# A change to a kernel

A Trainium2 kernel in Tile. Each change is traced through the code before it is run; then its result is given, and at the end why.

## The inputs

From the reference program:

~~~python
D_MODEL = 1024
BATCH = 1
SEQ = 1024
DEPTH = 1
CHUNK = 64
Q_BLOCK = 128
HEAD_DIM = 64
FOX_HEADS = 8
SB_HEADS = 8
FOX_WIDTH = FOX_HEADS * HEAD_DIM
SB_WIDTH = SB_HEADS * HEAD_DIM
MIX_WIDTH = FOX_WIDTH + SB_WIDTH
IN_SPLITS = (FOX_WIDTH, FOX_WIDTH, FOX_WIDTH, FOX_WIDTH, FOX_HEADS,
             SB_WIDTH, SB_WIDTH, SB_WIDTH, SB_WIDTH)
IN_WIDTH = 4 * FOX_WIDTH + FOX_HEADS + 4 * SB_WIDTH
DEEPNORM_ALPHA = (2.0 * DEPTH) ** 0.25
DEEPNORM_BETA = (8.0 * DEPTH) ** -0.25
LN_EPS = 1e-5
kernel_name = "hybrid_fox_stickbreaking_deepnorm_adaln"
_drawn_inputs = setup_inputs
def setup_inputs(seed: int = 0) -> dict:
    key = jax.random.key(seed)
    ks = jax.random.split(key, 16)
    x = jax.random.normal(ks[0], (BATCH, SEQ, D_MODEL), jnp.float32)
    c = jax.random.normal(ks[1], (BATCH, D_MODEL), jnp.float32)
    w_ada = jax.random.normal(ks[2], (DEPTH, D_MODEL, 3 * D_MODEL), jnp.float32) * (0.5 * D_MODEL ** -0.5)
    b_ada = 0.02 * jax.random.normal(ks[3], (DEPTH, 3 * D_MODEL), jnp.float32)
    col_scale = []
    for idx, w in enumerate(IN_SPLITS):
        is_value = idx in (2, 6)
        col_scale.append(jnp.full((w,), DEEPNORM_BETA if is_value else 1.0, jnp.float32))
    col_scale = jnp.concatenate(col_scale)
    w_in = jax.random.normal(ks[4], (DEPTH, D_MODEL, IN_WIDTH), jnp.float32) * (D_MODEL ** -0.5) * col_scale
    b_f = 2.0 + 0.5 * jax.random.normal(ks[5], (DEPTH, FOX_HEADS), jnp.float32)
    w_out = jax.random.normal(ks[6], (DEPTH, MIX_WIDTH, D_MODEL), jnp.float32) * (MIX_WIDTH ** -0.5) * DEEPNORM_BETA
    ln_g = 1.0 + 0.02 * jax.random.normal(ks[7], (DEPTH, D_MODEL), jnp.float32)
    ln_b = 0.02 * jax.random.normal(ks[8], (DEPTH, D_MODEL), jnp.float32)
    return {"x": x, "c": c, "w_ada": w_ada, "b_ada": b_ada, "w_in": w_in, "b_f": b_f,
            "w_out": w_out, "ln_g": ln_g, "ln_b": ln_b}
def setup_inputs(seed=0):
    import zlib
    import numpy as np
    out = dict(_drawn_inputs(seed))
    spreads = {}
    factors = {'b_ada': 8.0, 'b_f': 64.0, 'ln_g': 8.19, 'ln_b': 8.56}
    for name, (base, spread) in spreads.items():
        noise = np.random.default_rng([zlib.crc32(name.encode()), seed]).standard_normal(out[name].shape)
        drawn = base * np.exp(spread * noise) if base else spread * noise
        out[name] = __import__('jax').numpy.asarray(drawn.astype(out[name].dtype))
    for name, factor in factors.items():
        out[name] = (out[name] * factor).astype(out[name].dtype)
    return out
~~~

## The kernel

This version passes the check below.

~~~python
from contextlib import ExitStack
import concourse.bass as bass
import concourse.tile as tile
from concourse import mybir
from concourse.masks import make_identity
from concourse._compat import with_exitstack
F32 = mybir.dt.float32
F32R = mybir.dt.float32r
AF = mybir.ActivationFunctionType
ALU = mybir.AluOpType
P = 128
SEQ = 1024
D = 1024
NB = 8
NPAIR = 8
HD = 64
EPS = 1e-5
ALPHA = 2.0 ** 0.25
SCALE = HD ** -0.5
MASKED = -1.0e30
BIG = 3.0e38
@with_exitstack
def tile_hybrid_layer(
    ctx: ExitStack,
    tc: tile.TileContext,
    x: bass.AP,
    c_t: bass.AP,
    b_ss: bass.AP,
    b_gate: bass.AP,
    w_ss: bass.AP,
    w_gate: bass.AP,
    w_qkg: bass.AP,
    w_v0: bass.AP,
    w_v: bass.AP,
    b_f: bass.AP,
    w_out: bass.AP,
    ln_g: bass.AP,
    ln_b: bass.AP,
    out: bass.AP,
):
    nc = tc.nc
    cp = ctx.enter_context(tc.tile_pool(name="const", bufs=1))
    sb = ctx.enter_context(tc.tile_pool(name="sb", bufs=1))
    ps = ctx.enter_context(tc.tile_pool(name="ps", bufs=1, space=bass.MemoryType.PSUM))
    dr = ctx.enter_context(tc.tile_pool(name="dr", bufs=1, space=bass.MemoryType.DRAM))
    def big(tag, bufs, name, dt=F32, shape=None):
        return sb.tile(shape or [P, 1024], dt, tag=tag, bufs=bufs, name=name)
    def att_tile(name, dt=F32):
        return big("att", 5, name, dt)
    def pt_tile(which, name, dt=F32R, shape=None):
        return big("pth" if which == 0 else "ptl", 3, name, dt, shape)
    def acc_tile(name):
        return ps.tile([P, 512], F32, tag="acc", bufs=2, name=name)
    def t_tile(name):
        return ps.tile([P, 512], F32, tag="T", bufs=2, name=name)
    def s_tile(name):
        return ps.tile([P, 2, 512], F32, tag="S", bufs=2, name=name)
    ident = cp.tile([P, P], F32, tag="ident", name="ident")
    make_identity(nc, ident)
    tri = cp.tile([P, P], F32, tag="tri", name="tri")
    nc.gpsimd.memset(tri, 1.0)
    nc.gpsimd.affine_select(out=tri, in_=tri, pattern=[[1, P]], base=0,
                            channel_multiplier=-1, compare_op=ALU.is_ge, fill=0.0)
    ones = cp.tile([P, P], F32, tag="ones", name="ones")
    nc.gpsimd.memset(ones, 1.0)
    mhalf = cp.tile([P, 1], F32, tag="mhalf", name="mhalf")
    nc.gpsimd.memset(mhalf, -0.5)
    y_dr = dr.tile([NPAIR, P, SEQ], F32, tag="y_dr", name="y_dr")
    f_dr = dr.tile([8, SEQ], F32, tag="f_dr", name="f_dr")
    def load_w(key, src, n):
        r = sb.tile([P, 528], F32, tag="wraw", bufs=2, name=f"wr_{key}")
        nc.sync.dma_start(r[:, :n], src)
        return r
    def split_w(key, r, n):
        hi = sb.tile([P, 528], F32R, tag="whi", bufs=5, name=f"wh_{key}")
        lo = sb.tile([P, 528], F32R, tag="wlo", bufs=5, name=f"wl_{key}")
        nc.gpsimd.tensor_scalar(hi[:, :n], r[:, :n], 1.0, 1.0, op0=ALU.mult, op1=ALU.mult)
        nc.gpsimd.tensor_tensor(lo[:, :n], r[:, :n], hi.bitcast(F32)[:, :n], op=ALU.subtract)
        return hi, lo
    def fetch_half(p, m, h):
        r = load_w(f"{p}_{m}_{h}", w_qkg[p, m, h], 512)
        return split_w(f"{p}_{m}_{h}", r, 512)
    def fetch_m(p, m):
        return [fetch_half(p, m, h) for h in range(2)]
    wss_sb = []
    def load_ss(kb):
        t = sb.tile([P, NB, 256], F32, tag="v", bufs=3, name=f"wss_{kb}")
        nc.sync.dma_start(t, w_ss[kb])
        wss_sb.append(t)
    c_sb = cp.tile([P, NB], F32, tag="c_sb", name="c_sb")
    nc.sync.dma_start(c_sb, c_t)
    load_ss(0)
    xt = []
    def load_x(t):
        xi = att_tile(f"x_{t}") if t < 5 else pt_tile(0, f"x_{t}", F32)
        nc.sync.dma_start(xi, x[t * P:(t + 1) * P, :])
        xt.append(xi)
    for t in range(4):
        load_x(t)
    bss_sb = cp.tile([P, NB, 2], F32, tag="bss", name="bss_sb")
    nc.sync.dma_start(bss_sb, b_ss)
    M0 = (2, 0, 1)
    tiles0 = {m: [fetch_half(0, m, 0)] for m in M0[:2]}
    for t in range(4, NB):
        load_x(t)
    tiles0[1] = [fetch_half(0, 1, 0)]
    load_ss(1)
    load_ss(2)
    bf_sb = cp.tile([P, 8], F32, tag="bf", name="bf_sb")
    nc.sync.dma_start(bf_sb, b_f.to_broadcast([P, 8]))
    cm = cp.tile([P, NB], F32, tag="cm", name="cm")
    sc = cp.tile([P, NB], F32, tag="sc", name="sc")
    nc.scalar.activation(cm, c_sb, AF.Tanh, scale=0.5)
    nc.vector.scalar_tensor_tensor(sc, cm, 1.0, c_sb, op0=ALU.add, op1=ALU.mult)
    nc.vector.tensor_scalar(sc, sc, 0.5, None, op0=ALU.mult)
    def ln_stats(src, name):
        st = sb.tile([P, 2, 6], F32, tag="st", bufs=3, name=f"st_{name}")
        nc.vector.bn_stats(st[:, 0, :], src[:, 0:512])
        nc.vector.bn_stats(st[:, 1, :], src[:, 512:1024])
        mv = sb.tile([P, 2], F32, tag="mv", bufs=3, name=f"mv_{name}")
        nc.vector.bn_aggr(mv, st)
        rs = sb.tile([P, 2], F32, tag="rs", bufs=3, name=f"rs_{name}")
        nc.vector.tensor_scalar_add(rs[:, 0:1], mv[:, 1:2], EPS)
        nc.gpsimd.tensor_tensor(rs[:, 0:1], rs[:, 0:1], mhalf, op=ALU.pow)
        return mv, rs
    u_hi = [big(f"u{kb}", 1, f"uh_{kb}", F32R) for kb in range(NB)]
    u_lo = [big(f"v{kb}", 1, f"ul_{kb}", F32R) for kb in range(NB)]
    modc = cp.tile([P, NB, 2], F32, tag="modc", name="modc")
    def norm_x(t):
        mv, rs = ln_stats(xt[t], f"a{t}")
        nc.gpsimd.tensor_scalar(rs[:, 1:2], mv[:, 0:1], rs[:, 0:1], -1.0, op0=ALU.mult, op1=ALU.mult)
        nc.scalar.activation(xt[t], xt[t], AF.Identity, scale=rs[:, 0:1], bias=rs[:, 1:2])
    def mod_columns(kb):
        w = wss_sb[kb]
        mp = t_tile(f"mp_{kb}")
        if kb == 0:
            for s in range(2):
                for kt in range(NB):
                    nc.tensor.matmul(mp[:, s:s + 1], w[:, kt, s * P:(s + 1) * P], sc[:, kt:kt + 1],
                                     start=(kt == 0), stop=(kt == NB - 1))
        else:
            acc = sb.tile([P, 256], F32, tag="tm", bufs=2, name=f"macc_{kb}")
            nc.vector.tensor_scalar(acc, w[:, 0, :], sc[:, 0:1], None, op0=ALU.mult)
            for kt in range(1, NB):
                nc.vector.scalar_tensor_tensor(acc, w[:, kt, :], sc[:, kt:kt + 1], acc,
                                               op0=ALU.mult, op1=ALU.add)
            for s in range(2):
                nc.tensor.matmul(mp[:, s:s + 1], acc[:, s * P:(s + 1) * P], ones[:, 0:1],
                                 start=True, stop=True)
        nc.vector.tensor_tensor(modc[:, kb, :], mp[:, 0:2], bss_sb[:, kb, :], op=ALU.add)
        nc.vector.tensor_scalar_add(modc[:, kb, 0:1], modc[:, kb, 0:1], 1.0)
    u32 = {}
    def u_half(kb, h):
        if h == 0:
            u32[kb] = big("k", 3, f"u32_{kb}")
        s = slice(h * 512, h * 512 + 512)
        tp = t_tile(f"xT_{kb}_{h}")
        for j in range(4):
            nc.tensor.transpose(tp[:, j * P:(j + 1) * P], xt[4 * h + j][:, kb * P:(kb + 1) * P], ident)
        nc.scalar.activation(u32[kb][:, s], tp, AF.Identity,
                             scale=modc[:, kb, 0:1], bias=modc[:, kb, 1:2])
        nc.scalar.copy(u_hi[kb][:, s], u32[kb][:, s])
        eng = nc.vector if h == 0 or kb < 2 else nc.gpsimd
        eng.tensor_tensor(u_lo[kb][:, s], u32[kb][:, s], u_hi[kb].bitcast(F32)[:, s], op=ALU.subtract)
    def evac_q(p, ch, acc, qst):
        s = slice(ch * 512, ch * 512 + 512)
        for h in range(2):
            r = slice(h * HD, h * HD + HD)
            o = slice((1 - h) * HD, (1 - h) * HD + HD)
            nc.scalar.activation(qst[h][r, s], acc[r, :], AF.Copy, scale=SCALE)
            nc.vector.scalar_tensor_tensor(qst[h][o, s], acc[r, :], SCALE, qst[h].bitcast(F32)[r, s],
                                           op0=ALU.mult, op1=ALU.subtract)
    def evac_k(p, ch, acc, kst, klo):
        s = slice(ch * 512, ch * 512 + 512)
        for h in range(2):
            r = slice(h * HD, h * HD + HD)
            o = slice((1 - h) * HD, (1 - h) * HD + HD)
            nc.scalar.copy(kst[h][r, s], acc[r, :])
            kf = kst[h].bitcast(F32)
            nc.sync.dma_start(kf[o, s], kf[r, s])
            nc.vector.tensor_tensor(klo[r, s], acc[r, :], kf[r, s], op=ALU.subtract)
    def evac_g(p, ch, acc, sg):
        s = slice(ch * 512, ch * 512 + 512)
        e = sb.tile([P, 512], F32, tag="ge", bufs=1, name=f"ge_{p}_{ch}")
        nc.scalar.activation(e, acc, AF.Tanh, scale=0.5)
        nc.vector.scalar_tensor_tensor(sg[:, s], e, 1.0, acc, op0=ALU.add, op1=ALU.mult)
    def m_step(acc, tiles, kt, ch):
        hi, lo = tiles[kt // 4]
        c = slice((kt % 4) * P, (kt % 4) * P + P)
        s = slice(ch * 512, ch * 512 + 512)
        nc.tensor.matmul(acc, hi[:, c], u_hi[kt][:, s], start=(kt == 0), stop=False)
        nc.tensor.matmul(acc, hi[:, c], u_lo[kt][:, s], start=False, stop=False)
        nc.tensor.matmul(acc, lo[:, c], u_hi[kt][:, s], start=False, stop=(kt == NB - 1))
    qst, kst, klo, sgt, vt = {}, {}, {}, {}, {}
    def make_q(p):
        qst[p] = [big("q", 3, f"q_{p}_{h}", F32R) for h in range(2)]
    def make_k(p):
        kst[p] = [big("k", 3, f"k_{p}_{h}", F32R) for h in range(2)]
        klo[p] = big("kl", 2, f"kl_{p}", F32R)
    def make_g(p):
        sgt[p] = big("sg", 2, f"sg_{p}")
    def evac_m(p, m, ch, acc):
        if m == 0:
            evac_q(p, ch, acc, qst[p])
        elif m == 1:
            evac_k(p, ch, acc, kst[p], klo[p])
        else:
            evac_g(p, ch, acc, sgt[p])
    def gen_m(p, m):
        tiles = fetch_m(p, m)
        yield
        (make_q, make_k, make_g)[m](p)
        for ch in range(2):
            acc = acc_tile(f"m_{p}_{m}_{ch}")
            for kt in range(NB):
                m_step(acc, tiles, kt, ch)
                if kt == NB - 1:
                    evac_m(p, m, ch, acc)
                if kt % 2 == 1:
                    yield
    fsb = cp.tile([P, NB, 8], F32, tag="fsb", name="fsb")
    def gen_v(g):
        n = 264 if g == 0 else 256
        quarters = []
        for h in range(4):
            src = w_v0[h] if g == 0 else w_v[g - 1, h]
            quarters.append(split_w(f"v{g}_{h}", load_w(f"v{g}_{h}", src, 2 * n), 2 * n))
        yield
        for p in (2 * g, 2 * g + 1):
            vt[p] = sb.tile([P, NB, 256], F32R, tag="v", bufs=3, name=f"v_{p}")
        for t in range(NB):
            acc = acc_tile(f"v_{g}_{t}")
            ts_ = slice(t * P, (t + 1) * P)
            for kt in range(NB):
                hi, lo = quarters[kt // 2]
                s = slice((kt % 2) * n, (kt % 2) * n + n)
                nc.tensor.matmul(acc[:, :n], u_hi[kt][:, ts_], hi[:, s], start=(kt == 0), stop=False)
                nc.tensor.matmul(acc[:, :n], u_lo[kt][:, ts_], hi[:, s], start=False, stop=False)
                nc.tensor.matmul(acc[:, :n], u_hi[kt][:, ts_], lo[:, s], start=False, stop=(kt == NB - 1))
                if kt == 3:
                    yield
            for i in range(2):
                v4 = vt[2 * g + i].rearrange("p t (x c) -> p t x c", c=HD)
                a4 = acc[:, i * P:(i + 1) * P].rearrange("p (x c) -> p x c", c=HD)
                nc.scalar.copy(v4[:, t, 0::3, :], a4)
                nc.vector.tensor_tensor(v4[:, t, 1:3, :], a4, v4.bitcast(F32)[:, t, 0::3, :],
                                        op=ALU.subtract)
            if g == 0:
                nc.vector.tensor_tensor(fsb[:, t, :], acc[:, 256:264], bf_sb, op=ALU.add)
            yield
    def forget_logs():
        ff = fsb.rearrange("p t h -> p (t h)")
        ab = cp.tile([P, 64], F32, tag="fab", name="fab")
        lf = cp.tile([P, NB, 8], F32, tag="flf", name="flf")
        l2 = lf.rearrange("p t h -> p (t h)")
        pre = cp.tile([P, NB, 8], F32, tag="fpre", name="fpre")
        nc.vector.scalar_tensor_tensor(ab, ff, -1.0, ff, op0=ALU.mult, op1=ALU.max)
        nc.scalar.activation(ab, ab, AF.Exp, scale=-1.0)
        nc.scalar.activation(ab, ab, AF.Ln, bias=1.0)
        nc.vector.scalar_tensor_tensor(l2, ff, 0.0, ab, op0=ALU.min, op1=ALU.subtract)
        nc.vector.memset(pre[:, 0, :], 0.0)
        for t in range(1, NB):
            nc.vector.tensor_tensor(pre[:, t, :], pre[:, t - 1, :], lf[:, t - 1, :], op=ALU.add)
        return lf, pre
    def forget_rows(lf, pre):
        fp = s_tile("fcum")
        for t in range(NB):
            o = fp[:8, t // 4, (t % 4) * P:(t % 4) * P + P]
            nc.tensor.matmul(o, lf[:, t, :], tri, start=True, stop=False)
            nc.tensor.matmul(o, pre[:, t, :], ones, start=False, stop=True)
        fr = att_tile("frow")[:8, :]
        nc.scalar.activation(fr.rearrange("p (a b) -> p a b", a=2), fp[:8], AF.Copy, scale=-1.0)
        nc.sync.dma_start(f_dr, fr)
    fb = {}
    def load_fb(hh):
        fb[hh] = att_tile(f"fb_{hh}")
        nc.sync.dma_start(fb[hh], f_dr[hh:hh + 1, :].to_broadcast([P, SEQ]))
    st_w, st_pt = {}, {}
    def att_scores(u):
        p, h, i = u
        ke = (i + 1) * P
        ns = 1 if ke <= 512 else 2
        w = ke // ns
        r = slice(h * HD, h * HD + HD)
        qs = slice(i * P, i * P + P)
        dg = slice(ke - P, ke)
        if p < 4:
            f = fb[2 * p + h]
            nc.gpsimd.affine_select(out=f[:, dg], in_=f[:, dg], pattern=[[-1, P]], base=0,
                                    channel_multiplier=1, compare_op=ALU.is_ge, fill=MASKED)
        S = s_tile(f"S_{p}_{h}_{i}")
        for s in range(ns):
            ks = slice(s * w, s * w + w)
            nc.tensor.matmul(S[:, s, :w], qst[p][h][:, qs], kst[p][h][:, ks], start=True, stop=False)
            nc.tensor.matmul(S[:, s, :w], qst[p][h][r, qs], klo[p][r, ks], start=False, stop=True)
        v3 = lambda a: a[:, :ke].rearrange("p (a b) -> p a b", a=ns)
        if p < 4:
            a = att_tile(f"a_{p}_{h}_{i}")
            nm = sb.tile([P, 1], F32, tag="nm", bufs=4, name=f"nm_{p}_{h}_{i}")
            l = sb.tile([P, 1], F32, tag="l", bufs=4, name=f"l_{p}_{h}_{i}")
            nc.vector.tensor_tensor_reduce(out=v3(a), in0=S[:, :ns, :w], in1=v3(f),
                                           op0=ALU.add, op1=ALU.min, scale=-1.0, scalar=BIG,
                                           accum_out=nm)
            nc.scalar.activation(a[:, :ke], a[:, :ke], AF.Exp, scale=-1.0, bias=nm, accum_out=l)
            nc.vector.reciprocal(l, l)
            nc.gpsimd.tensor_scalar(a[:, :ke], a[:, :ke], l, 1.0, op0=ALU.mult, op1=ALU.mult)
            st_w[u] = a
        else:
            kp = att_tile(f"kp_{p}_{h}_{i}")
            be = att_tile(f"be_{p}_{h}_{i}")
            nc.scalar.activation(v3(kp), S[:, :ns, :w], AF.Sigmoid, scale=-1.0)
            nc.scalar.activation(v3(be), S[:, :ns, :w], AF.Sigmoid)
            for a, fill in ((kp, 1.0), (be, 0.0)):
                nc.gpsimd.affine_select(out=a[:, dg], in_=a[:, dg], pattern=[[-1, P]], base=-1,
                                        channel_multiplier=1, compare_op=ALU.is_ge, fill=fill)
            rv = kp[:, :ke][:, ::-1]
            nc.vector.tensor_tensor_scan(rv, rv, rv, initial=1.0, op0=ALU.mult, op1=ALU.min)
            nc.gpsimd.tensor_tensor(be[:, :ke - 1], be[:, :ke - 1], kp[:, 1:ke], op=ALU.mult)
            st_w[u] = be
    def att_transpose(u):
        p, h, i = u
        a = st_w.pop(u)
        j, qo = i // 2, (i % 2) * P
        for g in range((i // 4) + 1):
            n = min(4, i + 1 - 4 * g)
            if (p, h, j, g) not in st_pt:
                st_pt[p, h, j, g] = [pt_tile(x, f"pt{x}_{p}_{h}_{j}_{g}", F32R, [P, 4, 256])
                                     for x in range(2)]
            hi, lo = st_pt[p, h, j, g]
            tp = t_tile(f"T_{p}_{h}_{i}_{g}")
            for b in range(n):
                kb = 4 * g + b
                nc.tensor.transpose(tp[:, b * P:(b + 1) * P], a[:, kb * P:(kb + 1) * P], ident)
            t3 = tp[:, :n * P].rearrange("p (a b) -> p a b", a=n)
            nc.scalar.copy(hi[:, :n, qo:qo + P], t3)
            nc.vector.tensor_tensor(lo[:, :n, qo:qo + P], t3, hi.bitcast(F32)[:, :n, qo:qo + P],
                                    op=ALU.subtract)
    y_last = {}
    def att_pv(p, h, j):
        acc = acc_tile(f"pv_{p}_{h}_{j}")
        last = 2 * j + 1
        for kb in range(last + 1):
            hi, lo = st_pt[p, h, j, kb // 4]
            q0 = P if kb == last else 0
            lhs = vt[p][:, kb, h * P:(h + 1) * P]
            nc.tensor.matmul(acc[:, q0:256], lhs, hi[:, kb % 4, q0:], start=(kb == 0), stop=False)
            nc.tensor.matmul(acc[:, q0:256], lhs, lo[:, kb % 4, q0:], start=False, stop=(kb == last))
        r = slice(h * HD, h * HD + HD)
        o = slice((1 - h) * HD, (1 - h) * HD + HD)
        qs = slice(j * 256, j * 256 + 256)
        tm = sb.tile([P, 256], F32, tag="tm", bufs=2, name=f"tm_{p}_{h}_{j}")
        yt = sb.tile([P, 256], F32, tag="yt", bufs=2, name=f"yt_{p}_{h}_{j}")
        nc.scalar.copy(tm[r, :], acc[o, :256])
        nc.vector.tensor_tensor(yt[r, :], acc[r, :256], tm[r, :], op=ALU.add)
        nc.vector.scalar_tensor_tensor(yt[r, :], yt[r, :], 0.5, sgt[p][r, qs], op0=ALU.mult, op1=ALU.mult)
        nc.sync.dma_start(y_dr[p, r, qs], yt[r, :])
    def attention(units, fillers, n_fill, lag=2):
        done = [0]
        total = len(units) * 2
        def fill(step):
            want = n_fill * step // total
            while done[0] < want:
                done[0] += 1
                if next(fillers, "end") == "end":
                    return
        seen = set()
        for k in range(len(units) + lag):
            if k < len(units):
                att_scores(units[k])
            fill(2 * k + 1)
            if k >= lag:
                u = units[k - lag]
                att_transpose(u)
                fill(2 * k + 2)
                seen.add(u)
                if (u[0], u[1], u[2] ^ 1) in seen:
                    att_pv(u[0], u[1], u[2] // 2)
            else:
                fill(2 * k + 2)
        for _ in fillers:
            pass
    def chain(gens):
        for g in gens:
            yield from g
    stile = [s_tile(f"st_{m}") for m in range(2)]
    accs = {m: [stile[m][:, 0, :], stile[m][:, 1, :]] for m in range(2)}
    accs[2] = [acc_tile(f"st_2_{ch}") for ch in range(2)]
    mod_columns(0)
    for t in range(4):
        norm_x(t)
    u_half(0, 0)
    for m in M0:
        m_step(accs[m][0], tiles0[m], 0, 0)
    for t in range(4, NB):
        norm_x(t)
    u_half(0, 1)
    for m in M0:
        m_step(accs[m][1], tiles0[m], 0, 1)
    for m in M0:
        tiles0[m].append(fetch_half(0, m, 1))
    for kb in range(1, NB):
        mod_columns(kb)
        if kb + 2 < NB:
            load_ss(kb + 2)
        for h in range(2):
            u_half(kb, h)
        for m in M0:
            for ch in range(2):
                m_step(accs[m][ch], tiles0[m], kb, ch)
    make_g(0)
    make_q(0)
    make_k(0)
    for m in M0:
        for ch in range(2):
            evac_m(0, m, ch, accs[m][ch])
    for _ in gen_v(0):
        pass
    logs = forget_logs()
    for k, _ in enumerate(gen_m(1, 2)):
        if k == 4:
            forget_rows(*logs)
            load_fb(0)
            load_fb(1)
    gbc = {}
    def gen_gate():
        gbc[0] = att_tile("gate")
        nc.sync.dma_start(gbc[0], b_gate.to_broadcast([P, D]))
        yield
        for h in range(2):
            s = slice(h * 512, h * 512 + 512)
            ga = sb.tile([P, 512], F32, tag="ge", bufs=1, name=f"ga_{h}")
            for kt in range(NB):
                r = load_w(f"g{kt}_{h}", w_gate[kt, :, s], 512)
                if kt == 0:
                    nc.vector.tensor_scalar(ga, r[:, :512], sc[:, 0:1], None, op0=ALU.mult)
                else:
                    nc.vector.scalar_tensor_tensor(ga, r[:, :512], sc[:, kt:kt + 1], ga,
                                                   op0=ALU.mult, op1=ALU.add)
                yield
            gp = t_tile(f"gate_{h}")
            nc.tensor.matmul(gp, ones, ga, start=True, stop=True)
            nc.vector.tensor_tensor(gbc[0][:, s], gp, gbc[0][:, s], op=ALU.add)
            yield
    for p in range(NPAIR - 1):
        gens, n = [], 0
        if p % 2 == 1:
            gens.append(gen_v(p // 2 + 1))
            n += 17
        if 0 < p < NPAIR - 2:
            gens.append(gen_m(p + 1, 2))
            n += 9
        gens.append(gen_m(p + 1, 0))
        gens.append(gen_m(p + 1, 1))
        n += 18
        if p == 4:
            gens.append(gen_gate())
            n += 20
        units = [(p, h, i) for h in range(2) for i in reversed(range(NB))]
        attention(units, chain(gens), n)
        if p + 1 < 4:
            load_fb(2 * p + 2)
            load_fb(2 * p + 3)
    wo = []
    def load_wo():
        for pr in range(NPAIR):
            tag, bufs = (("q", 3), ("k", 3), ("kl", 2), ("v", 3))[pr % 4]
            r = big(tag, bufs, f"wor_{pr}")
            nc.sync.dma_start(r, w_out[pr * P:(pr + 1) * P, :])
            hi = big(f"u{pr}", 1, f"woh_{pr}", F32R)
            lo = big(f"v{pr}", 1, f"wol_{pr}", F32R)
            nc.gpsimd.tensor_scalar(hi, r, 1.0, 1.0, op0=ALU.mult, op1=ALU.mult)
            nc.vector.tensor_tensor(lo, r, hi.bitcast(F32), op=ALU.subtract)
            wo.append((hi, lo))
    p = NPAIR - 1
    units = [(p, h, i + d) for i in range(0, NB, 2) for h in range(2) for d in range(2)]
    attention(units, gen_m(p, 2), 20)
    load_wo()
    lgb = sb.tile([P, 2, 1024], F32, tag="v", bufs=3, name="lngb")
    nc.sync.dma_start(lgb[:, 0, :], ln_g.to_broadcast([P, D]))
    nc.sync.dma_start(lgb[:, 1, :], ln_b.to_broadcast([P, D]))
    gate = gbc[0]
    for t in range(NB):
        ts_ = slice(t * P, (t + 1) * P)
        y32 = sb.tile([P, NPAIR, P], F32, tag="q", bufs=3, name=f"y32_{t}")
        nc.sync.dma_start(y32, y_dr[:, :, ts_].rearrange("a p q -> p a q"))
        yh = pt_tile(0, f"yh_{t}", F32R, [P, NPAIR, P])
        yl = pt_tile(1, f"yl_{t}", F32R, [P, NPAIR, P])
        nc.gpsimd.tensor_scalar(yh, y32, 1.0, 1.0, op0=ALU.mult, op1=ALU.mult)
        nc.vector.tensor_tensor(yl, y32, yh.bitcast(F32), op=ALU.subtract)
        xr = big("k", 3, f"xr_{t}")
        nc.sync.dma_start(xr, x[ts_, :])
        r = att_tile(f"r_{t}")
        for h in range(2):
            s = slice(h * 512, h * 512 + 512)
            acc = acc_tile(f"o_{t}_{h}")
            for pr in range(NPAIR):
                hi, lo = wo[pr]
                nc.tensor.matmul(acc, yh[:, pr, :], hi[:, s], start=(pr == 0), stop=False)
                nc.tensor.matmul(acc, yl[:, pr, :], hi[:, s], start=False, stop=False)
                nc.tensor.matmul(acc, yh[:, pr, :], lo[:, s], start=False, stop=(pr == NPAIR - 1))
            nc.vector.tensor_tensor(r[:, s], acc, gate[:, s], op=ALU.mult)
            nc.vector.scalar_tensor_tensor(r[:, s], xr[:, s], ALPHA, r[:, s], op0=ALU.mult, op1=ALU.add)
        mv, rs = ln_stats(r, f"b{t}")
        for h in range(2):
            s = slice(h * 512, h * 512 + 512)
            nc.vector.scalar_tensor_tensor(r[:, s], r[:, s], mv[:, 0:1], lgb[:, 0, s],
                                           op0=ALU.subtract, op1=ALU.mult)
            nc.vector.scalar_tensor_tensor(r[:, s], r[:, s], rs[:, 0:1], lgb[:, 1, s],
                                           op0=ALU.mult, op1=ALU.add)
            nc.sync.dma_start(out[ts_, s], r[:, s])
_OUTS = [((1024, 1024), 'float32')]
def _layout(i):
    import numpy as np
    w_ada, b_ada, w_in, w_out = (np.asarray(i[k])[0] for k in ('w_ada', 'b_ada', 'w_in', 'w_out'))
    a = {}
    a['x'] = np.asarray(i['x'])[0]
    a['c_t'] = np.asarray(i['c']).reshape(8, 128).T
    a['b_ss'] = np.stack([b_ada[1024:2048].reshape(8, 128), b_ada[:1024].reshape(8, 128)], 2).transpose(1, 0, 2)
    a['b_gate'] = b_ada[None, 2048:]
    ss = np.stack([w_ada[:, 1024:2048], w_ada[:, :1024]], 0).reshape(2, 8, 128, 8, 128)
    a['w_ss'] = ss.transpose(3, 2, 1, 0, 4).reshape(8, 128, 8, 256)
    a['w_gate'] = w_ada[:, 2048:].reshape(8, 128, 1024)
    base = {'q': (0, 2056), 'k': (512, 2568), 'v': (1024, 3080), 'g': (1536, 3592)}
    def cols(n, p):
        o = base[n][p // 4] + (p % 4) * 128
        return w_in[:, o:o + 128]
    m = np.stack([np.stack([cols(n, p) for n in 'qkg'], 0) for p in range(8)], 0)
    a['w_qkg'] = m.reshape(8, 3, 2, 4, 128, 128).transpose(0, 1, 2, 4, 3, 5).reshape(8, 3, 2, 128, 512)
    def quarter(w):
        n = w.shape[1]
        return w.reshape(4, 2, 128, n).transpose(0, 2, 1, 3).reshape(4, 128, 2 * n)
    v = [np.concatenate([cols('v', 2 * g), cols('v', 2 * g + 1)], 1) for g in range(4)]
    a['w_v0'] = quarter(np.concatenate([v[0], w_in[:, 2048:2056]], 1))
    a['w_v'] = np.stack([quarter(w) for w in v[1:]], 0)
    a['b_f'] = np.asarray(i['b_f'])
    a['w_out'] = w_out
    a['ln_g'] = np.asarray(i['ln_g'])
    a['ln_b'] = np.asarray(i['ln_b'])
    return a
def kernel(**inputs):
    import numpy as _np
    import concourse.bacc as _bacc
    import concourse.tile as _tile
    from concourse import mybir as _mybir
    from concourse.bass_utils import run_bass_kernel_spmd as _run
    nc = _bacc.Bacc("TRN2", target_bir_lowering=False, num_devices=1)
    arrays, args = {}, []
    for name, v in _layout(inputs).items():
        a = _np.ascontiguousarray(v)
        arrays[f"in_{name}_dram"] = a
        args.append(nc.dram_tensor(f"in_{name}_dram", a.shape, _mybir.dt.from_np(a.dtype), kind="ExternalInput").ap())
    for i, (shape, dtype) in enumerate(_OUTS):
        dt = _mybir.dt.from_np(_np.dtype(dtype))
        args.append(nc.dram_tensor(f"out_{i}_dram", shape, dt, kind="ExternalOutput").ap())
    with _tile.TileContext(nc) as tc:
        tile_hybrid_layer(tc, *args)
    r = _run(nc, [arrays], core_ids=[0])
    return r.results[0]["out_0_dram"].reshape(1, 1024, 1024)
~~~

## The check

Each version is built for the chip and then run in the instruction-level simulator with its race detector on. The run must end, and the outputs must be finite and agree with the reference within bounds. A version can fail by a data race, a semaphore race, a deadlock, NaN or inf, wrong values, a read of memory that it has not written, or a refusal by the build. The simulator fills memory that was never written with NaN and refuses most reads of bytes that still belong to an earlier tile. Tile gives a tile its slot at its first write; tiles of one tag take their slots in the order in which the code first writes them, while other ready work may be reordered; a deadlock over slots is found when the kernel is built.

## Change 1, to the kernel above

~~~diff
--- before.py
+++ after.py
@@ -30,7 +30,7 @@
     w_ss: bass.AP,
     w_gate: bass.AP,
     w_qkg: bass.AP,
-    w_v0: bass.AP,
+    w_vf: bass.AP,
     w_v: bass.AP,
     b_f: bass.AP,
     w_out: bass.AP,
@@ -99,15 +99,9 @@
         load_x(t)
     bss_sb = cp.tile([P, NB, 2], F32, tag="bss", name="bss_sb")
     nc.sync.dma_start(bss_sb, b_ss)
-    M0 = (2, 0, 1)
-    tiles0 = {m: [fetch_half(0, m, 0)] for m in M0[:2]}
+    load_ss(1)
     for t in range(4, NB):
         load_x(t)
-    tiles0[1] = [fetch_half(0, 1, 0)]
-    load_ss(1)
-    load_ss(2)
-    bf_sb = cp.tile([P, 8], F32, tag="bf", name="bf_sb")
-    nc.sync.dma_start(bf_sb, b_f.to_broadcast([P, 8]))
     cm = cp.tile([P, NB], F32, tag="cm", name="cm")
     sc = cp.tile([P, NB], F32, tag="sc", name="sc")
     nc.scalar.activation(cm, c_sb, AF.Tanh, scale=0.5)
@@ -128,25 +122,29 @@
     modc = cp.tile([P, NB, 2], F32, tag="modc", name="modc")
     def norm_x(t):
         mv, rs = ln_stats(xt[t], f"a{t}")
-        nc.gpsimd.tensor_scalar(rs[:, 1:2], mv[:, 0:1], rs[:, 0:1], -1.0, op0=ALU.mult, op1=ALU.mult)
+        nc.vector.tensor_scalar(rs[:, 1:2], mv[:, 0:1], rs[:, 0:1], -1.0, op0=ALU.mult, op1=ALU.mult)
         nc.scalar.activation(xt[t], xt[t], AF.Identity, scale=rs[:, 0:1], bias=rs[:, 1:2])
     def mod_columns(kb):
         w = wss_sb[kb]
         mp = t_tile(f"mp_{kb}")
-        if kb == 0:
+        if kb < 2:
             for s in range(2):
                 for kt in range(NB):
                     nc.tensor.matmul(mp[:, s:s + 1], w[:, kt, s * P:(s + 1) * P], sc[:, kt:kt + 1],
                                      start=(kt == 0), stop=(kt == NB - 1))
         else:
-            acc = sb.tile([P, 256], F32, tag="tm", bufs=2, name=f"macc_{kb}")
-            nc.vector.tensor_scalar(acc, w[:, 0, :], sc[:, 0:1], None, op0=ALU.mult)
-            for kt in range(1, NB):
-                nc.vector.scalar_tensor_tensor(acc, w[:, kt, :], sc[:, kt:kt + 1], acc,
-                                               op0=ALU.mult, op1=ALU.add)
+            parts = [sb.tile([P, 256], F32, tag=g, bufs=2, name=f"macc_{g}_{kb}") for g in ("tm", "yt")]
+            for kt in range(NB):
+                acc = parts[kt % 2]
+                if kt < 2:
+                    nc.vector.tensor_scalar(acc, w[:, kt, :], sc[:, kt:kt + 1], None, op0=ALU.mult)
+                else:
+                    nc.vector.scalar_tensor_tensor(acc, w[:, kt, :], sc[:, kt:kt + 1], acc,
+                                                   op0=ALU.mult, op1=ALU.add)
             for s in range(2):
-                nc.tensor.matmul(mp[:, s:s + 1], acc[:, s * P:(s + 1) * P], ones[:, 0:1],
-                                 start=True, stop=True)
+                for i, acc in enumerate(parts):
+                    nc.tensor.matmul(mp[:, s:s + 1], acc[:, s * P:(s + 1) * P], ones[:, 0:1],
+                                     start=(i == 0), stop=(i == 1))
         nc.vector.tensor_tensor(modc[:, kb, :], mp[:, 0:2], bss_sb[:, kb, :], op=ALU.add)
         nc.vector.tensor_scalar_add(modc[:, kb, 0:1], modc[:, kb, 0:1], 1.0)
     u32 = {}
@@ -160,7 +158,7 @@
         nc.scalar.activation(u32[kb][:, s], tp, AF.Identity,
                              scale=modc[:, kb, 0:1], bias=modc[:, kb, 1:2])
         nc.scalar.copy(u_hi[kb][:, s], u32[kb][:, s])
-        eng = nc.vector if h == 0 or kb < 2 else nc.gpsimd
+        eng = nc.vector if h == 0 else nc.gpsimd
         eng.tensor_tensor(u_lo[kb][:, s], u32[kb][:, s], u_hi[kb].bitcast(F32)[:, s], op=ALU.subtract)
     def evac_q(p, ch, acc, qst):
         s = slice(ch * 512, ch * 512 + 512)
@@ -220,10 +218,10 @@
                     yield
     fsb = cp.tile([P, NB, 8], F32, tag="fsb", name="fsb")
     def gen_v(g):
-        n = 264 if g == 0 else 256
+        n = 264 if g == 2 else 256
         quarters = []
         for h in range(4):
-            src = w_v0[h] if g == 0 else w_v[g - 1, h]
+            src = w_vf[h] if g == 2 else w_v[g - (g > 2), h]
             quarters.append(split_w(f"v{g}_{h}", load_w(f"v{g}_{h}", src, 2 * n), 2 * n))
         yield
         for p in (2 * g, 2 * g + 1):
@@ -245,7 +243,7 @@
                 nc.scalar.copy(v4[:, t, 0::3, :], a4)
                 nc.vector.tensor_tensor(v4[:, t, 1:3, :], a4, v4.bitcast(F32)[:, t, 0::3, :],
                                         op=ALU.subtract)
-            if g == 0:
+            if g == 2:
                 nc.vector.tensor_tensor(fsb[:, t, :], acc[:, 256:264], bf_sb, op=ALU.add)
             yield
     def forget_logs():
@@ -284,8 +282,8 @@
         r = slice(h * HD, h * HD + HD)
         qs = slice(i * P, i * P + P)
         dg = slice(ke - P, ke)
-        if p < 4:
-            f = fb[2 * p + h]
+        if p >= 4:
+            f = fb[2 * (p - 4) + h]
             nc.gpsimd.affine_select(out=f[:, dg], in_=f[:, dg], pattern=[[-1, P]], base=0,
                                     channel_multiplier=1, compare_op=ALU.is_ge, fill=MASKED)
         S = s_tile(f"S_{p}_{h}_{i}")
@@ -294,7 +292,7 @@
             nc.tensor.matmul(S[:, s, :w], qst[p][h][:, qs], kst[p][h][:, ks], start=True, stop=False)
             nc.tensor.matmul(S[:, s, :w], qst[p][h][r, qs], klo[p][r, ks], start=False, stop=True)
         v3 = lambda a: a[:, :ke].rearrange("p (a b) -> p a b", a=ns)
-        if p < 4:
+        if p >= 4:
             a = att_tile(f"a_{p}_{h}_{i}")
             nm = sb.tile([P, 1], F32, tag="nm", bufs=4, name=f"nm_{p}_{h}_{i}")
             l = sb.tile([P, 1], F32, tag="l", bufs=4, name=f"l_{p}_{h}_{i}")
@@ -354,81 +352,63 @@
         nc.vector.tensor_tensor(yt[r, :], acc[r, :256], tm[r, :], op=ALU.add)
         nc.vector.scalar_tensor_tensor(yt[r, :], yt[r, :], 0.5, sgt[p][r, qs], op0=ALU.mult, op1=ALU.mult)
         nc.sync.dma_start(y_dr[p, r, qs], yt[r, :])
-    def attention(units, fillers, n_fill, lag=2):
-        done = [0]
-        total = len(units) * 2
-        def fill(step):
-            want = n_fill * step // total
-            while done[0] < want:
-                done[0] += 1
-                if next(fillers, "end") == "end":
-                    return
-        seen = set()
-        for k in range(len(units) + lag):
-            if k < len(units):
-                att_scores(units[k])
-            fill(2 * k + 1)
-            if k >= lag:
-                u = units[k - lag]
-                att_transpose(u)
-                fill(2 * k + 2)
-                seen.add(u)
-                if (u[0], u[1], u[2] ^ 1) in seen:
-                    att_pv(u[0], u[1], u[2] // 2)
-            else:
-                fill(2 * k + 2)
-        for _ in fillers:
-            pass
     def chain(gens):
         for g in gens:
             yield from g
+    M0 = (2, 0, 1)
     stile = [s_tile(f"st_{m}") for m in range(2)]
     accs = {m: [stile[m][:, 0, :], stile[m][:, 1, :]] for m in range(2)}
     accs[2] = [acc_tile(f"st_2_{ch}") for ch in range(2)]
-    mod_columns(0)
     for t in range(4):
         norm_x(t)
+    mod_columns(0)
+    tiles0 = {m: [fetch_half(0, m, 0)] for m in M0}
     u_half(0, 0)
+    mod_columns(1)
+    u_half(1, 0)
     for m in M0:
         m_step(accs[m][0], tiles0[m], 0, 0)
     for t in range(4, NB):
         norm_x(t)
     u_half(0, 1)
+    u_half(1, 1)
+    load_ss(2)
     for m in M0:
-        m_step(accs[m][1], tiles0[m], 0, 1)
+        m_step(accs[m][0], tiles0[m], 1, 0)
     for m in M0:
         tiles0[m].append(fetch_half(0, m, 1))
-    for kb in range(1, NB):
-        mod_columns(kb)
-        if kb + 2 < NB:
-            load_ss(kb + 2)
-        for h in range(2):
-            u_half(kb, h)
-        for m in M0:
-            for ch in range(2):
+    for m in M0:
+        for kb in range(2):
+            m_step(accs[m][1], tiles0[m], kb, 1)
+    for kb in range(3, NB):
+        load_ss(kb)
+    mod_columns(2)
+    for h in range(2):
+        u_half(2, h)
+    for kb in range(2, NB):
+        if kb + 1 < NB:
+            mod_columns(kb + 1)
+            for h in range(2):
+                u_half(kb + 1, h)
+        for ch in range(2):
+            for m in M0:
                 m_step(accs[m][ch], tiles0[m], kb, ch)
+    bf_sb = cp.tile([P, 8], F32, tag="bf", name="bf_sb")
+    nc.sync.dma_start(bf_sb, b_f.to_broadcast([P, 8]))
     make_g(0)
     make_q(0)
     make_k(0)
     for m in M0:
         for ch in range(2):
             evac_m(0, m, ch, accs[m][ch])
-    for _ in gen_v(0):
-        pass
-    logs = forget_logs()
-    for k, _ in enumerate(gen_m(1, 2)):
-        if k == 4:
-            forget_rows(*logs)
-            load_fb(0)
-            load_fb(1)
     gbc = {}
     def gen_gate():
-        gbc[0] = att_tile("gate")
+        gt = sb.tile([P, 2, D], F32, tag="v", bufs=3, name="gate")
+        gbc[0] = gt[:, 1, :]
         nc.sync.dma_start(gbc[0], b_gate.to_broadcast([P, D]))
-        yield
         for h in range(2):
             s = slice(h * 512, h * 512 + 512)
-            ga = sb.tile([P, 512], F32, tag="ge", bufs=1, name=f"ga_{h}")
+            ga = gt[:, 0, s]
             for kt in range(NB):
                 r = load_w(f"g{kt}_{h}", w_gate[kt, :, s], 512)
                 if kt == 0:
@@ -436,56 +416,85 @@
                 else:
                     nc.vector.scalar_tensor_tensor(ga, r[:, :512], sc[:, kt:kt + 1], ga,
                                                    op0=ALU.mult, op1=ALU.add)
-                yield
             gp = t_tile(f"gate_{h}")
             nc.tensor.matmul(gp, ones, ga, start=True, stop=True)
             nc.vector.tensor_tensor(gbc[0][:, s], gp, gbc[0][:, s], op=ALU.add)
-            yield
-    for p in range(NPAIR - 1):
-        gens, n = [], 0
-        if p % 2 == 1:
-            gens.append(gen_v(p // 2 + 1))
-            n += 17
-        if 0 < p < NPAIR - 2:
-            gens.append(gen_m(p + 1, 2))
-            n += 9
-        gens.append(gen_m(p + 1, 0))
-        gens.append(gen_m(p + 1, 1))
-        n += 18
-        if p == 4:
-            gens.append(gen_gate())
-            n += 20
-        units = [(p, h, i) for h in range(2) for i in reversed(range(NB))]
-        attention(units, chain(gens), n)
-        if p + 1 < 4:
-            load_fb(2 * p + 2)
-            load_fb(2 * p + 3)
+        yield
+    def gen_forget():
+        forget_rows(*forget_logs())
+        load_fb(0)
+        load_fb(1)
+        yield
     wo = []
     def load_wo():
         for pr in range(NPAIR):
-            tag, bufs = (("q", 3), ("k", 3), ("kl", 2), ("v", 3))[pr % 4]
+            tag, bufs = (("q", 3), ("k", 3), ("kl", 2), ("sg", 2))[pr % 4]
             r = big(tag, bufs, f"wor_{pr}")
             nc.sync.dma_start(r, w_out[pr * P:(pr + 1) * P, :])
             hi = big(f"u{pr}", 1, f"woh_{pr}", F32R)
             lo = big(f"v{pr}", 1, f"wol_{pr}", F32R)
-            nc.gpsimd.tensor_scalar(hi, r, 1.0, 1.0, op0=ALU.mult, op1=ALU.mult)
-            nc.vector.tensor_tensor(lo, r, hi.bitcast(F32), op=ALU.subtract)
+            nc.scalar.copy(hi, r)
+            eng = nc.vector if pr % 2 == 0 else nc.gpsimd
+            eng.tensor_tensor(lo, r, hi.bitcast(F32), op=ALU.subtract)
             wo.append((hi, lo))
-    p = NPAIR - 1
-    units = [(p, h, i + d) for i in range(0, NB, 2) for h in range(2) for d in range(2)]
-    attention(units, gen_m(p, 2), 20)
-    load_wo()
+    slots = [
+        ([gen_v(0), gen_m(1, 2), gen_m(1, 0), gen_m(1, 1)], 44),
+        ([gen_v(1), gen_m(2, 2), gen_m(2, 0), gen_m(2, 1)], 44),
+        ([gen_m(3, 2), gen_m(3, 0), gen_m(3, 1)], 27),
+        ([gen_v(2), gen_forget(), gen_m(4, 2), gen_m(4, 0), gen_m(4, 1)], 45),
+        ([gen_m(5, 2), gen_m(5, 0), gen_m(5, 1)], 27),
+        ([gen_v(3), gen_m(6, 2), gen_m(6, 0), gen_m(6, 1)], 44),
+        ([gen_gate(), gen_m(7, 0), gen_m(7, 1)], 19),
+        ([gen_m(7, 2)], 9),
+    ]
+    LEAD = 4
+    LAG = 2
+    fillers = chain([g for gens, _ in slots for g in gens])
+    done = [0]
+    def fill(step):
+        step += LEAD
+        p = min(step // 32, NPAIR)
+        want = sum(n for _, n in slots[:p])
+        if p < NPAIR:
+            want += slots[p][1] * (step % 32) // 32
+        while done[0] < want:
+            done[0] += 1
+            next(fillers, None)
+    def order(p):
+        if p < 4:
+            return [(p, h, i) for h in range(2) for i in range(NB)]
+        if p < NPAIR - 1:
+            return [(p, h, i) for h in range(2) for i in reversed(range(NB))]
+        return [(p, h, i + d) for i in reversed(range(0, NB, 2)) for h in range(2) for d in (1, 0)]
+    units = [u for p in range(NPAIR) for u in order(p)]
+    seen = set()
+    for k in range(len(units) + LAG):
+        if k < len(units):
+            att_scores(units[k])
+            p, h, i = units[k]
+            if 4 <= p < NPAIR - 1 and i == 0:
+                load_fb(2 * (p - 4) + h + 2)
+        fill(2 * k + 1)
+        if k >= LAG:
+            u = units[k - LAG]
+            att_transpose(u)
+            seen.add(u)
+            fill(2 * k + 2)
+            if (u[0], u[1], u[2] ^ 1) in seen:
+                att_pv(u[0], u[1], u[2] // 2)
+        if k == 16 * (NPAIR - 1) + 4:
+            load_wo()
     lgb = sb.tile([P, 2, 1024], F32, tag="v", bufs=3, name="lngb")
     nc.sync.dma_start(lgb[:, 0, :], ln_g.to_broadcast([P, D]))
     nc.sync.dma_start(lgb[:, 1, :], ln_b.to_broadcast([P, D]))
     gate = gbc[0]
-    for t in range(NB):
+    for t in (6, 7, 4, 5, 2, 3, 0, 1):
         ts_ = slice(t * P, (t + 1) * P)
         y32 = sb.tile([P, NPAIR, P], F32, tag="q", bufs=3, name=f"y32_{t}")
         nc.sync.dma_start(y32, y_dr[:, :, ts_].rearrange("a p q -> p a q"))
         yh = pt_tile(0, f"yh_{t}", F32R, [P, NPAIR, P])
         yl = pt_tile(1, f"yl_{t}", F32R, [P, NPAIR, P])
-        nc.gpsimd.tensor_scalar(yh, y32, 1.0, 1.0, op0=ALU.mult, op1=ALU.mult)
+        nc.scalar.copy(yh, y32)
         nc.vector.tensor_tensor(yl, y32, yh.bitcast(F32), op=ALU.subtract)
         xr = big("k", 3, f"xr_{t}")
         nc.sync.dma_start(xr, x[ts_, :])
@@ -520,7 +529,7 @@
     ss = np.stack([w_ada[:, 1024:2048], w_ada[:, :1024]], 0).reshape(2, 8, 128, 8, 128)
     a['w_ss'] = ss.transpose(3, 2, 1, 0, 4).reshape(8, 128, 8, 256)
     a['w_gate'] = w_ada[:, 2048:].reshape(8, 128, 1024)
-    base = {'q': (0, 2056), 'k': (512, 2568), 'v': (1024, 3080), 'g': (1536, 3592)}
+    base = {'q': (2056, 0), 'k': (2568, 512), 'v': (3080, 1024), 'g': (3592, 1536)}
     def cols(n, p):
         o = base[n][p // 4] + (p % 4) * 128
         return w_in[:, o:o + 128]
@@ -530,10 +539,10 @@
         n = w.shape[1]
         return w.reshape(4, 2, 128, n).transpose(0, 2, 1, 3).reshape(4, 128, 2 * n)
     v = [np.concatenate([cols('v', 2 * g), cols('v', 2 * g + 1)], 1) for g in range(4)]
-    a['w_v0'] = quarter(np.concatenate([v[0], w_in[:, 2048:2056]], 1))
-    a['w_v'] = np.stack([quarter(w) for w in v[1:]], 0)
+    a['w_vf'] = quarter(np.concatenate([v[2], w_in[:, 2048:2056]], 1))
+    a['w_v'] = np.stack([quarter(v[g]) for g in (0, 1, 3)], 0)
     a['b_f'] = np.asarray(i['b_f'])
-    a['w_out'] = w_out
+    a['w_out'] = np.concatenate([w_out[512:], w_out[:512]], 0)
     a['ln_g'] = np.asarray(i['ln_g'])
     a['ln_b'] = np.asarray(i['ln_b'])
     return a
@@ -552,7 +561,7 @@
     for i, (shape, dtype) in enumerate(_OUTS):
         dt = _mybir.dt.from_np(_np.dtype(dtype))
         args.append(nc.dram_tensor(f"out_{i}_dram", shape, dt, kind="ExternalOutput").ap())
-    with _tile.TileContext(nc) as tc:
+    with _tile.TileContext(nc, schedule_with_timeline_sim=True) as tc:
         tile_hybrid_layer(tc, *args)
     r = _run(nc, [arrays], core_ids=[0])
     return r.results[0]["out_0_dram"].reshape(1, 1024, 1024)
~~~

### Trace

1. Hunks in order.
 - `w_v0` becomes `w_vf`. `load_ss(1)` moves before the last x loads; the fetches, `load_ss(2)` and `bf_sb` leave the top.
 - `norm_x` moves its `rs[:, 1:2]` product from gpsimd to vector.
 - `mod_columns` uses the matmul form for kb < 2, otherwise two partial sums in tags "tm" and "yt".
 - `u_half` uses vector only for h == 0.
 - `gen_v` puts the forget columns in g == 2.
 - `att_scores` makes pairs 4 to 7 the forget pairs.
 - `attention()` is removed. The start-up is reordered: `load_ss` for 3..7 goes before `mod_columns(2)`, and `bf_sb` goes after the main loop.
 - `gen_v(0)` and `gen_m(1, 2)` are no longer run alone. `gen_gate` takes a "v" tile, and `gen_forget` is new.
 - `load_wo` uses "sg" instead of "v", and scalar for hi.
 - One loop over 128 units has a `slots` table, `LEAD = 4` and `LAG = 2`; `load_wo` runs at k = 116. The tail order changes.
 - `_layout` swaps the bases, the w_out halves and the w_v order. TileContext gets `schedule_with_timeline_sim=True`.

2. Do the swapped bases agree? Pair 0 now takes columns 2056.. (stick-breaking) and pair 4 takes column 0 (forget). `w_v` holds v[0], v[1], v[3]; `w_v[g - (g > 2), h]` gives 0, 1 and, for g = 3, 2. w_out rows 512.. come first, which matches pairs 0-3. The LayerNorm output is indexed by t only. The layout is consistent.

3. Start-up, tag "v" with 3 slots. wss_0, wss_1 and wss_2 fill it. `load_ss(3)` and `load_ss(4)` reuse the slots of wss_0 and wss_1, whose readers `mod_columns(0)` and `mod_columns(1)` are already written. `load_ss(5)` waits for `mod_columns(2)`, coded later. That call needs wss_2, "tm", "yt" and a T bank, none of which comes from wss_5. No cycle here.

4. Start-up, "whi" with 5 slots: six halves. The sixth is (0,1,1), first used at kb = 4. It waits for the first half of m = 2, last used at kb = 3, ch 1. Nothing up to kb = 3 reads the sixth. Closed.

5. PE accumulation order. accs[m][0] starts at kt = 0, then takes kt = 1. accs[m][1] takes `kb in range(2)` and then the main loop from 2. Each bank sees kt = 0..7 once. In the split mod sum, column s has i = 0 with start and i = 1 with stop. Column 0 is complete before column 1's start clears the bank's bits, and the Trainium skill's PSUM page says that start clears bits, not data. The values hold.

6. `bf_sb` is a closure name bound before any filler runs and is read only in `gen_v(2)`. Banks: acc 2, T 2, S 2×2, which makes eight. Both fit. The Trainium skill does not say anything about the new TileContext argument.

7. Filler counts. `gen_v` yields 1 + 8×2 = 17 times and `gen_m` 1 + 2×4 = 9 times. Slot 0 is 17 + 27 = 44, slot 3 is 45 with `gen_forget`, and slot 6 is 1 + 18 = 19. All constants agree.

8. Is vt[0] written before the first `att_pv`? Unit 1 = (0,0,1) is transposed at k = 3, after `fill(8)`: step 12, want 44·12//32 = 16. After 16 yields t = 0..6 are written, and pv(0,0,0) reads kb 0 and 1. At k = 5, step 16 gives 22 and `gen_v(0)` is finished. Read order holds.

9. kst, tag "k" with 3 slots. kst[1][1] needs kst[0][0] released. Its first write is at filler 40, so 44·s//32 ≥ 40 needs s = 30, which is `fill(26)` at k = 12. The last reader of kst[0][0], the scores of (0,0,7), came at k = 7. This one is in order.

10. Question: does `LEAD` pull `gen_v(1)` ahead of the last readers of vt[0]? Tag "v" has 3 slots: vt[0], vt[1], vt[2], and then vt[3] needs vt[0]'s. The last readers of vt[0] are pv(0,1,2) and pv(0,1,3). Pair 0 is in ascending order, so units 8..15 are (0,1,0..7). pv(0,1,2) follows unit 13 at k = 15, and pv(0,1,3) follows unit 15 at k = 17.

11. The fills around that point:
 - k = 14, `fill(29)`: step 33, p = 1, want 44 + 44·1//32 = 45. `gen_v(1)` fetches its quarters.
 - k = 14, `fill(30)`: step 34, want 44 + 88//32 = 46. v_1_0 is first written in tag "acc".
 - k = 15, `fill(31)`: step 35, want 44 + 132//32 = 48. Number 47 ends t = 0: `nc.scalar.copy(v4[:, t, 0::3, :], a4)` with i = 0 writes vt[2] and with i = 1 first writes vt[3]. Number 48 starts v_1_1.
 - k = 15, `fill(32)`: step 36, want 44 + 176//32 = 49. t = 1 ends, again with a write to vt[3].
 - Still k = 15, after that fill: `if (u[0], u[1], u[2] ^ 1) in seen:` is true for (0,1,5), and pv_0_1_2 is the next "acc" tile.

12. Can pv_0_1_2 get a bank? "acc" has `bufs=2`. One slot is held by v_1_0, whose reader is the i = 1 copy into vt[3]. The other is held by v_1_1, which has the same reader kind. Neither copy can run until vt[3] has a slot. The three "v" slots hold vt[0], vt[1] (read throughout pair 1) and vt[2]. vt[0] is released only after all its accessors, and pv_0_1_2 is one of them through `lhs = vt[p][:, kb, h * P:(h + 1) * P]`.

13. The cycle: pv_0_1_2 waits for an acc slot; v_1_0 waits for the copy to vt[3]; vt[3] waits for vt[0]; vt[0] waits for pv_0_1_2. Could reordering open it? Tiles of one tag are first written in code order, so pv_0_1_2 cannot overtake v_1_0 or v_1_1 in "acc", and vt[3] cannot take a slot that another tile holds. Moving other ready work adds no slot. The earlier loop drained pair 0's pv calls before the next pair's fillers started; that separation went with `attention()`.

14. Remaining places. `load_fb(2 * (p - 4) + h + 2)` follows the last score of each head, and p = 4, h = 0 gives fb[2]; p = 6, h = 1 gives fb[7]: complete. The two unit orders cover every (p, h, i). `load_wo` at k = 116 calls fill step 237 beforehand: p = 7, want 19·0 + full slots 0-6 plus 9·13//32 = 3, so `gen_m(7, 2)` is unfinished, while `load_wo` writes the "u" and "v" kb tags whose old tiles u_hi and u_lo it still reads. That is a second doubtful place, but it lies later than pair 0.

15. Weighing. The cycle of step 13 rests on fixed slot counts and code order, so it holds on every schedule and should be met when the build assigns slots, before anything is simulated. The later `load_wo` ordering ranks behind it. The forecast is a deadlock over slots between tags "acc" and "v" at the hand-over from pair 0 to `gen_v(1)`.

Verdict before the run: it deadlocks (chance of passing: 5 in 100).

### Result

The version deadlocked.

~~~text
DeadlockException: Deadlock detected!
Tile wh_2_2_1_2080 (needed by I-2082, InstTensorScalarPtr from kernel.py::77) is waiting for a slot of tag 'whi' of pool 'sb' (bufs=5); all of that tag's slots are held by wh_2_2_0_2074, wh_v1_0_1604, wh_v1_1_1610, wh_v1_2_1616, wh_v1_3_1622.
Tile wr_2_0_1_2241 (needed by I-2242, InstDMACopy from kernel.py::72) is waiting for a slot of tag 'wraw' of pool 'sb' (bufs=2); all of that tag's slots are held by wr_2_0_0_2235, wr_2_2_1_2078.
Tile v_3_1642 (needed by I-1685, InstTensorCopy from kernel.py::243) is waiting for a slot of tag 'v' of pool 'sb' (bufs=3); all of that tag's slots are held by v_0_750, v_1_751, v_2_1641.
Tile pv_0_1_2_1728 (needed by I-1729, InstMatmult from kernel.py::344) is waiting for a slot of tag 'acc' of pool 'ps' (bufs=2); all of that tag's slots are held by v_1_0_1643, v_1_1_1687.
Tile pt0_0_1_3_1_1782 (needed by I-1788, InstTensorCopy from kernel.py::333) is waiting for a slot of tag 'pth' of pool 'sb' (bufs=3); all of that tag's slots are held by pt0_0_1_2_0_1626, pt0_0_1_2_1_1635, pt0_0_1_3_0_1773.
Tile T_1_0_0_0_1942 (needed by I-1943, InstMatmult from kernel.py::331) is waiting for a slot of tag 'T' of pool 'ps' (bufs=2); all of that tag's slots are held by T_0_1_6_1_1784, T_0_1_7_1_1855.
Tile S_1_0_6_2150 (needed by I-2151, InstMatmult from kernel.py::292) is waiting for a slot of tag 'S' of pool 'ps' (bufs=2); all of that tag's slots are held by S_1_0_4_2033, S_1_0_5_2092.
Tile be_1_0_4_2039 (needed by I-2041, InstActivation from kernel.py::310) is waiting for a slot of tag 'att' of pool 'sb' (bufs=5); all of that tag's slots are held by be_1_0_0_1751, be_1_0_1_1823, be_1_0_2_1918, be_1_0_3_1966, kp_1_0_4_2038.
If the tiles on a line above must be live at the same time, raise bufs= for their tag or give some of them another tag.
  line 564, in kernel: with _tile.TileContext(nc, schedule_with_timeline_sim=True) as tc:
~~~

## Trying a fix

Step 13 found it: `pv_0_1_2_1728` waits on `acc`, held by `v_1_0_1643` and `v_1_1_1687`, while `v_3_1642` waits on `v`, held by `v_0_750`, `v_1_751`, `v_2_1641`. Fillers must start after the previous pair's products; `gen_m(7, 2)`, step 14, must finish before pair 7.

~~~diff
--- before.py
+++ after.py
@@ -445,17 +445,16 @@
         ([gen_m(5, 2), gen_m(5, 0), gen_m(5, 1)], 27),
         ([gen_v(3), gen_m(6, 2), gen_m(6, 0), gen_m(6, 1)], 44),
-        ([gen_gate(), gen_m(7, 0), gen_m(7, 1)], 19),
-        ([gen_m(7, 2)], 9),
+        ([gen_gate(), gen_m(7, 2), gen_m(7, 0), gen_m(7, 1)], 28),
+        ([], 0),
     ]
-    LEAD = 4
     LAG = 2
+    HOLD = 2 * LAG
     fillers = chain([g for gens, _ in slots for g in gens])
     done = [0]
     def fill(step):
-        step += LEAD
         p = min(step // 32, NPAIR)
         want = sum(n for _, n in slots[:p])
         if p < NPAIR:
-            want += slots[p][1] * (step % 32) // 32
+            want += slots[p][1] * max(step % 32 - HOLD, 0) // (32 - HOLD)
         while done[0] < want:
             done[0] += 1
~~~

Each slot now starts after fill 32p+4 and the last product of pair p-1, and ends by fill 32p+32. That frees `vt[0]`, `vt[2]`, `vt[4]` and, for the gate, `vt[5]`. `gen_v(0)` has 6, 12 and 18 units done at fills 8, 12 and 16, enough for pair 0. `load_wo` follows every reader of `u_hi`. The main risk is a second fault in "att" beside `fb_0` and `fb_1` in pair 3, or in the reordered start-up. Chance of passing: 80 in 100.

The patched version passed the check.

The run confirms that the hold and the new slot 6 together cure the fault for the check; no chip ran the patched version, and neither hunk was tested alone. "18 units done" is false for `gen_v(0)`: it has 17. "must finish before pair 7" is too strict: before `att_pv(7, 0, 3)` suffices. "Fillers must start after the previous pair's products" is too strict as well: of the fillers, only `gen_v(1)`, `gen_v(2)`, `gen_v(3)` and `gen_gate` need the "v" slot of a `vt` tile that the previous pair reads, and `gen_m(p, 2)` from p = 2 on needs the "sg" slot of an `sgt` tile that it reads. Holding every filler adds more order than needed and gives up the lead across pairs and fillers during pair 7.

## Why change 1 failed

The deciding rule comes from the check's description: tiles of one tag are first written in code order. Besides, a slot stays with a tile until its last use. Neither a wait nor a reordering can place `att_pv(0, 1, 2)` ahead of accumulators coded before it. Before the change, `attention` coded every `att_pv` of pair 0 before `gen_v(1)` was created.

On a chip. The build stops while the instructions are being ordered, so no program exists and nothing reaches a chip.

The trace in hindsight. The forecast was right, and steps 10 to 13 decided it. Two details are false, without effect on the forecast. Step 8 puts the transpose of unit 1 after `fill(8)`, but at k = 3 the code calls `att_transpose` before `fill(8)` and only `att_pv` after it. Step 14 speaks of two unit orders, but `order` has three: pairs 0 to 3, pairs 4 to 6, and pair 7; together they do cover every unit. Step 14's doubt has an earlier side that it did not name: `att_pv(7, 0, 3)` at k = 115 reads `sgt[7]` when only 3 of the 9 units of `gen_m(7, 2)` are coded, before its first evacuation (recounted, not run). The patched version has all 9 coded by `fill(224)`, ahead of that product and of `load_wo`. It keeps the scheduling argument that step 6 left open, and passes with it.

To carry over. When a per-phase loop becomes one software-pipelined loop with a lead, compute for each tag the step at which the next phase's tiles are first written, and compare it with the last read of the tile whose slot they need. Check whether that last reader itself needs a slot, such as "acc" here, that the early work already holds.
